# A change to a kernel

A Trainium2 kernel in Tile. Each change is traced through the code before it is run; then its result is given, and at the end why.

## The inputs

From the reference program:

~~~python
D_MODEL = 1024
BATCH = 1
SEQ = 2048
DEPTH = 1
CHUNK = 64
Q_BLOCK = 128
MEM_LEN = 256
EPS = 1e-6
MLA_HEADS = 4
MLA_Q_RANK = 256
MLA_KV_RANK = 128
MLA_NOPE = 64
MLA_ROPE = 32
MLA_V = 128
ROPE_THETA = 10000.0
FOX_HEADS = 4
FOX_DIM = 64
CHK_HEADS = 4
CHK_DIM = 64
CHK_LEFT = 8
BAND = (CHK_LEFT + 1) * CHUNK
REL_MAX = 128
REL_SIZE = (CHUNK - 1) + REL_MAX + 1
A_WIDTH = MLA_HEADS * MLA_V
B_WIDTH = FOX_HEADS * FOX_DIM
C_WIDTH = CHK_HEADS * CHK_DIM
MIX_WIDTH = A_WIDTH + B_WIDTH + C_WIDTH
IN_SIZES = (MLA_Q_RANK, MLA_KV_RANK, MLA_ROPE,
            B_WIDTH, B_WIDTH, B_WIDTH, FOX_HEADS,
            C_WIDTH, C_WIDTH, C_WIDTH)
IN_WIDTH = sum(IN_SIZES)
IN_SPLIT_POINTS = tuple(int(v) for v in np.cumsum(IN_SIZES)[:-1])
CROSS_HEADS = 4
CROSS_DIM = 128
CROSS_WIDTH = CROSS_HEADS * CROSS_DIM
FFN_HIDDEN = ((-(-(8 * D_MODEL) // 3) + 255) // 256) * 256
kernel_name = 'hybrid_mla_fox_chunkrel_block'
_drawn_inputs = setup_inputs
def setup_inputs(seed: int = 0) -> dict:
    key = jax.random.key(seed)
    ks = jax.random.split(key, 24)
    def nrm(k, shape, fan_in):
        return jax.random.normal(k, shape, jnp.float32) * (fan_in ** -0.5)
    def gain(k, shape):
        return 1.0 + 0.05 * jax.random.normal(k, shape, jnp.float32)
    L = DEPTH
    return {
        'x': jax.random.normal(ks[0], (BATCH, SEQ, D_MODEL), jnp.float32),
        'mem': jax.random.normal(ks[1], (BATCH, MEM_LEN, D_MODEL), jnp.float32),
        'norm_mix': gain(ks[2], (L, D_MODEL)),
        'w_in': nrm(ks[3], (L, D_MODEL, IN_WIDTH), D_MODEL),
        'q_norm': gain(ks[4], (L, MLA_Q_RANK)),
        'w_uq': nrm(ks[5], (L, MLA_Q_RANK, MLA_HEADS * (MLA_NOPE + MLA_ROPE)), MLA_Q_RANK),
        'kv_norm': gain(ks[6], (L, MLA_KV_RANK)),
        'w_ukv': nrm(ks[7], (L, MLA_KV_RANK, MLA_HEADS * (MLA_NOPE + MLA_V)), MLA_KV_RANK),
        'f_bias': jax.random.uniform(ks[8], (L, FOX_HEADS), jnp.float32, minval=1.0, maxval=4.0),
        'rel_bias': 0.3 * jax.random.normal(ks[9], (L, CHK_HEADS, REL_SIZE), jnp.float32),
        'out_norm': gain(ks[10], (L, MIX_WIDTH)),
        'w_o': nrm(ks[11], (L, MIX_WIDTH, D_MODEL), MIX_WIDTH),
        'norm_cross': gain(ks[12], (L, D_MODEL)),
        'norm_mem': gain(ks[13], (L, D_MODEL)),
        'w_cq': nrm(ks[14], (L, D_MODEL, CROSS_WIDTH), D_MODEL),
        'w_ckv': nrm(ks[15], (L, D_MODEL, 2 * CROSS_WIDTH), D_MODEL),
        'w_co': nrm(ks[16], (L, CROSS_WIDTH, D_MODEL), CROSS_WIDTH),
        'norm_ffn': gain(ks[17], (L, D_MODEL)),
        'w_gu': nrm(ks[18], (L, D_MODEL, 2 * FFN_HIDDEN), D_MODEL),
        'w_down': nrm(ks[19], (L, FFN_HIDDEN, D_MODEL), FFN_HIDDEN),
        'final_norm': gain(ks[20], (D_MODEL,)),
    }
def setup_inputs(seed=0):
    import zlib
    import numpy as np
    out = dict(_drawn_inputs(seed))
    spreads = {}
    factors = {'norm_cross': 8.0, 'norm_mem': 8.0, 'norm_ffn': 8.0}
    for name, (base, spread) in spreads.items():
        noise = np.random.default_rng([zlib.crc32(name.encode()), seed]).standard_normal(out[name].shape)
        drawn = base * np.exp(spread * noise) if base else spread * noise
        out[name] = jnp.asarray(drawn.astype(out[name].dtype))
    for name, factor in factors.items():
        out[name] = (out[name] * factor).astype(out[name].dtype)
    return out
~~~

## The kernel

This version passes the check below. Parts that the changes do not touch are left out, as marked.

~~~python
from contextlib import ExitStack
import concourse.bass as bass
import concourse.tile as tile
from concourse import mybir
from concourse.masks import make_identity
from concourse._compat import with_exitstack
F32 = mybir.dt.float32
F32R = mybir.dt.float32r
BF16 = mybir.dt.bfloat16
AF = mybir.ActivationFunctionType
ALU = mybir.AluOpType
PSUM = bass.MemoryType.PSUM
P = 128
S = 2048
D = 1024
KT = D // P
MEM = 256
EPS = 1e-6
NCH = 4
CH = 512
# ... lines 21 to 27 left out
def kernel_body(ctx: ExitStack, tc: tile.TileContext, a: dict, out: bass.AP, dbg=None):
    nc = tc.nc
    dbg = dbg or {}
    def f32(ap):
        return ap.bitcast(F32)
    def pool(es, name, **k):
        return es.enter_context(tc.tile_pool(name=name, bufs=1, reuse_waits="tile", **k))
# ... lines 35 to 38 left out
    s_mqn = [[scratch([2, P, CH], f"s_mqn{m}_{c}") for c in range(NCH)] for m in range(2)]
    s_mqr = [scratch([2, P, CH], f"s_mqr{c}") for c in range(NCH)]
    s_mk = [[scratch([2, P, CH], f"s_mk{m}_{c}") for c in range(NCH)] for m in range(2)]
    s_kpe = [scratch([2, 32, CH], f"s_kpe{c}") for c in range(NCH)]
    s_mv = [scratch([2, CH, 512], f"s_mv{c}") for c in range(NCH)]
    s_qk = [[scratch([2, P, CH], f"s_qk{m}_{c}") for c in range(NCH)] for m in range(8)]
    s_fcv = [scratch([CH, 8, P], f"s_fcv{c}") for c in range(NCH)]
    s_cum = scratch([2, 2, 4, 16, P], "s_cum")
    s_ck = scratch([2, P, 4, MEM], "s_ck")
    s_cv = scratch([2, P, 2, 512], "s_cv")
    s_y = [scratch([CH, D], f"s_y{c}") for c in range(NCH)]
    s_x2 = [scratch([CH, D], f"s_x2_{c}") for c in range(NCH)]
    s_x3 = [scratch([CH, D], f"s_x3_{c}") for c in range(NCH)]
    s_h2 = [scratch([CH, D], f"s_h2_{c}") for c in range(NCH)]
    s_h3 = [scratch([CH, D], f"s_h3_{c}") for c in range(NCH)]
    s_g = [[scratch([P, HALF], f"s_g{i}_{f}") for f in range(NF)] for i in range(2)]
    nc.scalar.preload_act_table_set("natural_log_exp_and_others")
    const = pool(ctx, "const")
    sp = pool(ctx, "small")
    ident = const.tile([P, P], F32, name="ident")
    make_identity(nc, ident)
    ident2 = const.tile([P, 64], F32, name="ident2")
    nc.vector.tensor_add(ident2, ident[:, 0:64], ident[:, 64:128])
    mask_d = const.tile([P, CH], F32, name="mask_d")
    nc.gpsimd.memset(mask_d, 0.0)
    nc.gpsimd.affine_select(out=mask_d[:, CH - P:CH], in_=mask_d[:, CH - P:CH], pattern=[[-1, P]],
                            compare_op=ALU.is_ge, fill=BIG, base=0, channel_multiplier=1)
    gains = const.tile([P, 48], F32, name="gains")
# ... lines 67 to 85 stand in the diff
            seq += [(lh, rh), (lh, rl), (ll, rh)]
        n = len(seq)
        for i, (l, r) in enumerate(seq):
# ... lines 89 to 110 stand in the diff
            nc.vector.tensor_scalar(out=dst[:, lo:hi], in0=src[:, lo:hi], scalar1=rs[:, i:i + 1],
                                    scalar2=nt[:, i:i + 1], op0=ALU.mult, op1=ALU.mult)
    def transpose_split(hts, goff, hpool, ppool, tag, bufs, ptag="tp", pbufs=2):
        steps, r = transpose_steps(hts, goff, hpool, ppool, tag, bufs, ptag, pbufs)
        for f in steps:
            f()
        return r
    def transpose_steps(hts, goff, hpool, ppool, tag, bufs, ptag="tp", pbufs=2):
        hs, ls = [], []
        n = len(hts) * P
        def one(kt):
            ps = ppool.tile([P, CH], F32, name="tr_ps", tag=ptag, bufs=pbufs)
            for t, ht in enumerate(hts):
                nc.tensor.transpose(ps[:, t * P:(t + 1) * P], ht[:, kt * P:(kt + 1) * P], ident)
            g = gains[:, goff + kt:goff + kt + 1]
            th = hpool.tile([P, n], F32R, name="trh", tag=tag + "h", bufs=bufs)
            tl = hpool.tile([P, n], F32R, name="trl", tag=tag + "l", bufs=bufs)
            nc.scalar.mul(th, ps[:, 0:n], g)
            nc.vector.scalar_tensor_tensor(out=tl, in0=ps[:, 0:n], scalar=g, in1=f32(th),
                                           op0=ALU.mult, op1=ALU.subtract)
            hs.append(th)
            ls.append(tl)
        return [lambda kt=kt: one(kt) for kt in range(KT)], (hs, ls)
    def split(raw, hi, lo):
        nc.vector.tensor_copy(hi, raw)
        nc.gpsimd.tensor_sub(lo, raw, f32(hi))
    def split_ps(ps, hi, lo):
        nc.scalar.copy(hi, ps)
        nc.vector.tensor_sub(lo, ps, f32(hi))
    with ExitStack() as es:
        xp = pool(es, "p1x")
        op = pool(es, "p1o")
        hp = pool(es, "p1h")
        wp = pool(es, "p1w")
# ... lines 145 to 189 stand in the diff
        def store2(dst, sh, sl, rows=P):
            nc.sync.dma_start(dst[0], f32(sh[0:rows, :]))
            nc.sync.dma_start(dst[1], f32(sl[0:rows, :]))
        def block0(c, hT, w):
            hh, hl = hT
# ... lines 195 to 212 stand in the diff
            sink = cst[:, c * 4:c * 4 + 4, 1, :]
            kp = op.tile([P, 4, 32], F32, name="kp", tag="kp", bufs=2)
            tab = op.tile([P, 2, CH], F32, name="tab", tag="tab", bufs=1)
            nc.sync.dma_start(tab, a["ropeT"][:, :, c * CH:(c + 1) * CH].rearrange("i p n -> p i n"))
            cT = []
            def rope_k():
                t1 = op.tile([P, 4, 16], F32, name="t1", tag="t1", bufs=2)
                t2 = op.tile([P, 4, 16], F32, name="t2", tag="t2", bufs=2)
                x1, x2 = kr[:, :, 0:16], kr[:, :, 16:32]
# ... lines 222 to 229 left out
            def turn_c(j):
                ps = pp.tile([P, CH], F32, name="cTp", tag="tp", bufs=2)
                for t in range(4):
                    nc.tensor.transpose(ps[:, t * P:(t + 1) * P], cn[t][:, j * P:(j + 1) * P], ident)
                g = gains[:, G_Q + j:G_Q + j + 1]
                th = op.tile([P, CH], F32R, name="cTh", tag=f"cTh{j}", bufs=1)
                tl = op.tile([P, CH], F32R, name="cTl", tag=f"cTl{j}", bufs=1)
                nc.scalar.mul(th, ps, g)
                nc.vector.scalar_tensor_tensor(out=tl, in0=ps, scalar=g, in1=f32(th), op0=ALU.mult, op1=ALU.subtract)
                cT.append((th, tl))
            def turn_k():
                ps = pp.tile([P, CH], F32, name="kpT", tag="tp", bufs=2)
                for t in range(4):
                    nc.tensor.transpose(ps[0:32, t * P:(t + 1) * P], kp[:, t, :], ident)
                sh, sl = stage("kpT")
                split_ps(ps[0:32, :], sh[0:32, :], sl[0:32, :])
                store2(s_kpe[c], sh, sl, 32)
            def queries(m):
                ps = pp.tile([P, CH], F32, name="m2", tag="m2", bufs=3)
                mm3(ps, [((uqh[:, k, m, :], uql[:, k, m, :]), cT[k]) for k in range(2)])
                sh, sl = stage("st")
                split_ps(ps, sh, sl)
                store2(s_mqn[m][c], sh, sl)
            rr = []
            def rope_q():
                for m in range(2):
                    ps = pp.tile([P, CH], F32, name="m2", tag="m2", bufs=3)
                    mm3(ps, [((uqh[:, k, 2 + m, :], uql[:, k, 2 + m, :]), cT[k]) for k in range(2)])
                    r = op.tile([P, CH], F32, name="r", tag=f"r{m}", bufs=1)
                    nc.vector.tensor_mul(r, ps, tab[:, m, :])
                    rr.append(r)
                nc.vector.tensor_add(rr[0], rr[0], rr[1])
            def rope_q2():
                sh, sl = stage("st")
                nc.scalar.copy(sh, rr[0])
                nc.gpsimd.tensor_sub(sl, rr[0], f32(sh))
                store2(s_mqr[c], sh, sl)
            def keys(m):
                ps = pp.tile([P, CH], F32, name="m2", tag="m2", bufs=3)
                mm3(ps, [((ukh[:, m * P:(m + 1) * P], ukl[:, m * P:(m + 1) * P]), cT[2])])
                sh, sl = stage("st")
                split_ps(ps, sh, sl)
                store2(s_mk[m][c], sh, sl)
            def vals(t):
                ts = slice(t * P, (t + 1) * P)
                ps = pp.tile([P, CH], F32, name="m2", tag="m2", bufs=3)
                mm3(ps, [((cT[2][0][:, ts], cT[2][1][:, ts]), (ukh[:, 256:768], ukl[:, 256:768]))])
                sh, sl = stage("st")
                split_ps(ps, sh, sl)
                store2([s_mv[c][i, t * P:(t + 1) * P, :] for i in range(2)], sh, sl)
            return ([rope_k] + [lambda j=j: turn_c(j) for j in range(3)] + [turn_k]
                    + [rope_q, lambda: queries(0), lambda: queries(1), rope_q2]
                    + [lambda m=m: keys(m) for m in range(2)]
                    + [lambda t=t: vals(t) for t in range(4)])
        def block1(c, hT, w, t):
            hh, hl = hT
            ts = slice(t * P, (t + 1) * P)
            ps = pp.tile([P, CH], F32, name="mm", tag="mm", bufs=3)
# ... lines 288 to 295 stand in the diff
            def tile_(m):
                ms = slice(m * P, (m + 1) * P)
# ... lines 298 to 309 stand in the diff
            fp = op
            fb = fp.tile([P, 4], F32, name="fb")
            nc.scalar.dma_start(fb, a["f_bias"].partition_broadcast(P).rearrange("p o f -> p (o f)"))
            wa = fp.tile([P, 420], F32, name="fwa", tag="ck", bufs=2)
            wb = fp.tile([P, 420], F32, name="fwb", tag="ck", bufs=2)
            z, e, u, v = (wa[:, 64 * i:64 * i + 64].rearrange("p (t h) -> p t h", h=4) for i in range(4))
            nc.vector.tensor_add(z, lf, fb.unsqueeze(1).broadcast_to([P, 16, 4]))
            nc.vector.tensor_scalar(out=u, in0=z, scalar1=-1.0, scalar2=None, op0=ALU.mult)
            nc.vector.tensor_tensor(out=v, in0=z, in1=u, op=ALU.min)
            nc.scalar.activation(e, v, AF.Exp)
            nc.vector.tensor_scalar(out=u, in0=e, scalar1=1.0, scalar2=None, op0=ALU.add)
            nc.vector.tensor_scalar(out=v, in0=u, scalar1=-1.0, scalar2=None, op0=ALU.add)
            nc.vector.tensor_sub(v, e, v)
            nc.scalar.activation(e, u, AF.Ln)
            nc.vector.reciprocal(u, u)
            nc.vector.tensor_mul(v, v, u)
# ... lines 326 to 333 stand in the diff
            zf = z.rearrange("p t h -> p (t h)")
            p1 = pp.tile([P, CH], F32, name="fg1", tag="m2", bufs=3)
            nc.tensor.matmul(p1[:, 0:64], tri, zf, start=True, stop=True)
            p2 = pp.tile([P, CH], F32, name="fg2", tag="m2", bufs=3)
            nc.tensor.matmul(p2[:, 0:64], ones, zf, start=True, stop=True)
            nc.vector.tensor_copy(e, p2[:, 0:64].rearrange("p (t h) -> p t h", h=4))
            nc.vector.memset(u[:, 0, :], 0.0)
# ... lines 341 to 346 left out
            p3 = pp.tile([P, CH], F32, name="fg3", tag="m2", bufs=3)
            nc.tensor.transpose(p3[0:64, 0:P], v.rearrange("p t h -> p (t h)"), ident)
            ch, cl = wa[0:64, 256:384], wb[0:64, 256:384]
            split_ps(p3[0:64, 0:P], ch.bitcast(F32R), cl.bitcast(F32R))
            for m in range(2):
                for i, x in enumerate((ch, cl)):
                    if m:
                        nc.vector.tensor_scalar(out=x, in0=x, scalar1=-1.0, scalar2=None, op0=ALU.mult)
                    nc.sync.dma_start(s_cum[m, i].rearrange("h t p -> (h t) p"), x)
        def merge(main, side):
            n = len(main)
            for i, f in enumerate(main):
# ... lines 359 to 381 stand in the diff
            merge(b1[4:8] + block23(2, c0, hT[c0], w2), side)
# ... lines 383 to 403 stand in the diff
            ts = slice(t * P, (t + 1) * P)
# ... lines 405 to 411 stand in the diff
        scp = pool(es, "asc")
        ptp = pool(es, "ap")
        bp = pool(es, "ab")
        pp = pool(es, "app", space=PSUM)
        class Unit:
            pass
        def qt(name, tag, bufs):
            p = bp if tag[0] == "c" or tag == "vb" else qp
            return p.tile([P, CH], F32R, name=name, tag=tag, bufs=bufs)
        KV = {}
        def prep(kind, h, g):
            u = Unit()
            u.kind, u.h, u.g = kind, h, g
            if kind == "M":
# ... lines 426 to 428 left out
                hs = slice((h % 2) * 64, (h % 2) * 64 + 64)
                for i, (q, k, v) in enumerate(((u.qa, ka, va), (u.qb, kb, vb))):
                    nc.sync.dma_start(f32(q[0:64, :]), s_mqn[h // 2][g][i, hs, :])
                    nc.sync.dma_start(f32(q[64:96, :]), s_mqr[g][i, h * 32:(h + 1) * 32, :])
                    nc.sync.dma_start(f32(k[0:64, :]), s_mk[h // 2][g][i, hs, :])
# ... lines 434 to 436 left out
                nc.sync.dma_start(f32(u.qa[96:100, :]), s_mask[0:4, :])
                nc.sync.dma_start(f32(ka[96:100, :]), s_mask[4:8, :])
# ... lines 439 to 441 left out
            hs = slice((h % 2) * 64, (h % 2) * 64 + 64)
            qs = [s_qk[m0 + h // 2][g][i, hs, :] for i in range(2)]
            ks = [s_qk[m0 + 2 + h // 2][g][i, hs, :] for i in range(2)]
# ... lines 445 to 469 left out
        BT = {}
        def bias_tab(h):
# ... lines 472 to 474 left out
            nc.scalar.mul(bt, bt, -1.0)
# ... lines 476 to 478 left out
        def scores(u):
            kind, h, g = u.kind, u.h, u.g
            u.p = []
            u.l = sp.tile([P, 4], F32, name="l", tag="l", bufs=4)
            u.w0 = []
            steps = []
            late = []
            def plan(t):
                i = 4 * g + t
                qs = slice(t * P, (t + 1) * P)
# ... lines 489 to 492 left out
                def piece(done, n, first):
                    if first:
# ... lines 495 to 498 left out
                        u.p.append(v.pt)
                        u.w0.append(k0)
                        v.m = sp.tile([P, 4], F32, name="m", tag="m", bufs=8)
                    ps = pp.tile([P, CH], F32, name="s", tag="s", bufs=3)
                    b = 0
                    while b < n:
# ... lines 505 to 507 left out
                        ks = slice(o * P, (o + run) * P)
# ... lines 509 to 528 left out
                    else:
                        b0 = (k0 - (i - 4) + done) * P
                        add = mask_d[:, CH - w:CH] if kind == "F" else BT[h][:, b0:b0 + w]
# ... lines 532 to 535 left out
                def exp():
                    nc.scalar.activation(v.pt[:, 0:nk * P], v.pt[:, 0:nk * P], AF.Exp, bias=v.prev, scale=-1.0,
                                         accum_out=u.l[:, t:t + 1])
# ... lines 539 to 552 left out
        def values(u):
# ... lines 554 to 559 left out
            st = Unit()
# ... lines 561 to 564 left out
            def tr(b):
                t0, t1 = cover(b)
                ps = pp.tile([P, CH], F32, name="tp", tag="tp", bufs=4)
# ... lines 568 to 570 left out
                hi = ptp.tile([P, CH], F32R, name="pth", tag="pth", bufs=6)
                lo = ptp.tile([P, CH], F32R, name="ptl", tag="ptl", bufs=6)
# ... lines 573 to 583 left out
            def pv(b):
                hi, lo, cs = pts.pop(b)
                kv = KV[kind, h, b // 4]
                vs = slice((b % 4) * P, (b % 4 + 1) * P)
                if b == blocks[0]:
                    st.ps = pp.tile([P, CH], F32, name="pv", tag="pv", bufs=1)
# ... lines 590 to 596 left out
            def fin():
# ... lines 598 to 601 left out
                ps = pp.tile([P, CH], F32, name="tp", tag="tp", bufs=4)
# ... lines 603 to 612 left out
                c0 = h * P if kind == "M" else (512 if kind == "F" else 768) + h * 64
# ... lines 614 to 638 left out
        held = [o for o in order if o[0] == "C"][-2:]
# ... lines 640 to 645 left out
        for _, s in scores(units[0]):
# ... lines 647 to 668 left out
    with ExitStack() as es:
        xp = pool(es, "ox")
        wp = pool(es, "ow")
        hp = pool(es, "oh")
        rp = pool(es, "or")
        pp = pool(es, "opp", space=PSUM)
        def loadw(src, tag, bufs, k):
            n = src.shape[1]
            th = wp.tile([P, n], F32R, name="wh_", tag=tag + "h", bufs=bufs)
            tl = wp.tile([P, n], F32R, name="wl_", tag=tag + "l", bufs=bufs)
# ... lines 679 to 683 left out
        def load_wq(k):
            th, tl = wqp.tile([P, 512], F32R, name=f"wqh{k}"), wqp.tile([P, 512], F32R, name=f"wql{k}")
# ... lines 686 to 689 left out
        def load_y(c):
            hts = []
            for t in range(2):
                yt = xp.tile([P, D], F32, name="yt", tag="yt", bufs=3)
                nc.sync.dma_start(yt, s_y[c // 2][(c % 2) * 256 + t * P:(c % 2) * 256 + (t + 1) * P, :])
                ht = xp.tile([P, D], F32, name="yht", tag="ht", bufs=4)
# ... lines 696 to 702 left out
        for c in range(8):
            hh, hl = yT.pop(c)
# ... lines 705 to 712 left out
            for t in range(2):
                ts = slice(t * P, (t + 1) * P)
                r0 = c * 256 + t * P
# ... lines 716 to 720 left out
                    ps = pp.tile([P, CH], F32, name="mm", tag="mm", bufs=6)
# ... lines 722 to 724 left out
                ht = rp.tile([P, D], F32, name="xh", tag="xh", bufs=2)
                rms_rows(xt, [(0, D)], ht, sp)
                nc.scalar.dma_start(s_h2[c // 2][rr, :], ht)
    with ExitStack() as es:
        xp = pool(es, "cx")
        hp = pool(es, "ch")
        ap_ = pool(es, "ca")
        rp = pool(es, "cr")
        wp = pool(es, "cw")
        pp = pool(es, "cpp", space=PSUM)
        def load_x2(c):
            hts = []
            for t in range(4):
                ht = xp.tile([P, D], F32, name="ht", tag="ht", bufs=4)
# ... lines 739 to 743 left out
        def cq(h, xT):
            hs = slice(h * P, (h + 1) * P)
# ... lines 746 to 751 left out
        def soft(h, q):
# ... lines 753 to 756 left out
            for t in range(4):
                ts = slice(t * P, (t + 1) * P)
# ... lines 759 to 763 left out
                nc.scalar.activation(pt[:, t, :], pt[:, t, :], AF.Exp, bias=m[:, t:t + 1], scale=-1.0,
                                     accum_out=l[:, t:t + 1])
# ... lines 766 to 769 left out
        def val(h, pt):
            hs = slice(h * P, (h + 1) * P)
# ... lines 772 to 786 left out
        def outp(c, oT, t):
            ts = slice(t * P, (t + 1) * P)
# ... lines 789 to 796 left out
            ht = rp.tile([P, D], F32, name="xh", tag="xh", bufs=2)
            rs, nt = rms_scale(xt, [(0, D)], ht, sp)
# ... lines 799 to 801 left out
        xT = turn(load_x2(0))
# ... lines 803 to 805 left out
        for k in range(4):
            r = rp.tile([P, D], F32, name="wraw", tag="x3", bufs=3)
            nc.sync.dma_start(r, a["w_co"][0][k * P:(k + 1) * P, :])
            wc.append((wp.tile([P, D], F32R, name=f"wch{k}"), wp.tile([P, D], F32R, name=f"wcl{k}")))
# ... lines 810 to 812 left out
        for c in range(NCH):
            if c + 1 < NCH:
                hts = load_x2(c + 1)
# ... lines 816 to 826 left out
            if c + 1 < NCH:
                xT = turn(hts)
# ... lines 829 to 834 left out
    with ExitStack() as es:
        xp = pool(es, "fx")
        hp = pool(es, "fh")
        wp = pool(es, "fw", side="right")
        gp = pool(es, "fg")
        hp2 = pool(es, "fh2")
        pp = pool(es, "fpp", space=PSUM)
        w_gu = a["w_gu"][0].rearrange("(k p) n -> p k n", p=P)
        def load_h(c):
            hts = []
            for t in range(4):
                ht = xp.tile([P, D], F32, name="ht", tag="ht", bufs=8)
# ... lines 847 to 851 left out
            return tuple(hb.tile([P, CH], F32R, name=f"b{n}_{j}{x}", tag=f"b{n}_{j}{x}", bufs=1) for x in "hl")
# ... lines 853 to 857 left out
        def blocks(h1, h2):
            B = {}
            lo, hi = slice(0, 512), slice(512, 1024)
# ... lines 861 to 867 left out
            def turn(n, rows):
                B[n] = [bt(n, j) for j in range(4)]
                for j in range(4):
                    ps = pp.tile([P, CH], F32, name="tp", tag="tp", bufs=2)
                    for t in range(4):
                        nc.tensor.transpose(ps[:, t * P:(t + 1) * P], rows[t][:, j * P:(j + 1) * P], ident)
                    nc.scalar.copy(B[n][j][0], ps)
                    nc.vector.tensor_sub(B[n][j][1], ps, f32(B[n][j][0]))
            def after1():
                turn("11", [h[:, lo] for h in h1])
                for t in range(4):
                    nc.gpsimd.tensor_add(h1[t][:, lo], h1[t][:, lo], t3[t])
            def after2():
                turn("21", [h[:, hi] for h in h1])
                for t in range(4):
                    nc.gpsimd.tensor_sub(h1[t][:, hi], h1[t][:, hi], h1[t][:, lo])
            return B, {"p1": after1, "p5": lambda: turn("t1", [h[:, lo] for h in h2]), "p2": after2,
                       "p6": lambda: turn("t2", [h[:, lo] for h in h1]), "p7": lambda: turn("t3", t3),
                       "p3": lambda: turn("22", [h[:, hi] for h in h2]),
                       "p4": lambda: turn("t4", [h[:, hi] for h in h1])}
        def prep_w(f):
            r = []
            for o in (0, FF):
                x = wp.tile([P, 2, CH], F32, name="graw", tag="graw", bufs=3)
                nc.sync.dma_start(x.rearrange("p i (k n) -> p (i k) n", n=P), w_gu[:, :, o + f * P:o + (f + 1) * P])
                r.append(x)
            a11, a12, a21, a22 = r[0][:, 0, :], r[0][:, 1, :], r[1][:, 0, :], r[1][:, 1, :]
            def ws(name):
                return wp.tile([P, CH], F32, name=name, tag=name, bufs=1)
# ... lines 897 to 902 left out
            for i, x in enumerate((a11, s1, a12, s2, s3, s4, a22)):
                t = tuple(wp.tile([P, CH], F32R, name="aw" + y, tag="aw" + y, bufs=5) for y in "hl")
                split2(x, t, i % 3)
                res.append(t)
            return res
        def block(ps, w, b):
            mm3(ps, [((w[0][:, j * P:(j + 1) * P], w[1][:, j * P:(j + 1) * P]), b[j]) for j in range(4)])
        def gated(half, f, B, after):
            a11, s1, a12, s2, s3, s4, a22 = prep_w(f)
            def acc(name):
                return pp.tile([P, CH], F32, name=name, tag="g", bufs=6)
# ... lines 914 to 917 left out
            nc.scalar.copy(p1, ps)
# ... lines 919 to 922 left out
            nc.scalar.copy(z5, ps)
# ... lines 924 to 955 left out
        for st in stages.values():
            st()
        for half in range(2):
            for f in range(NF):
                after = {}
                if f == NF - 3 and half == 0:
                    nB, nafter = blocks(load_h(2), load_h(3))
                if f == NF - 1 and half == 0:
                    after = nafter
                gated(half, f, B, after)
# ... lines 966 to 973 stand in the diff
        fgain = xp.tile([P, D], F32, name="fgain")
        acc = [xp.tile([P, D], F32, name=f"acc{t}") for t in range(16)]
        def load_f(f):
            g = rp.tile([P, S], F32, name="graw", tag="graw", bufs=2)
            for i in range(2):
                nc.sync.dma_start(g[:, i * HALF:(i + 1) * HALF], s_g[i][f])
            w = rp.tile([P, D], F32, name="draw", tag="draw", bufs=2)
            nc.sync.dma_start(w, a["w_down"][0][f * P:(f + 1) * P, :])
            return g, w
        def split_w(w, eng):
            wh = wp.tile([P, D], F32R, name="wdh", tag="wdh", bufs=4)
            wl = wp.tile([P, D], F32R, name="wdl", tag="wdl", bufs=4)
            nc.vector.tensor_copy(wh, w)
            eng.tensor_sub(wl, w, f32(wh))
            return wh, wl
        def split_c(g, c, eng):
            cs = slice(c * CH, (c + 1) * CH)
            gh = gp.tile([P, CH], F32R, name="gh", tag="gh", bufs=14)
            gl = gp.tile([P, CH], F32R, name="gl", tag="gl", bufs=14)
            nc.scalar.copy(gh, g[:, cs])
            eng.tensor_sub(gl, g[:, cs], f32(gh))
            return gh, gl
        for f0 in range(0, NF, GRP):
            raw = [load_f(f) for f in range(f0, f0 + GRP)]
            engs = (nc.vector, nc.gpsimd) if f0 == 0 else (nc.gpsimd, nc.gpsimd)
            ws = [split_w(w, engs[0]) for _, w in raw]
            gs = [[] for _ in raw]
            for c in range(NCH):
                for i, (g, _) in enumerate(raw):
                    gs[i].append(split_c(g, c, engs[i % 2]))
# ... lines 1004 to 1008 left out
            for t in range(16):
                ts = slice((t % 4) * P, (t % 4 + 1) * P)
                last = f0 + GRP == NF
                if last:
                    ss = sp.tile([P, 2], F32, name="ss", tag="ss", bufs=4)
                    junk = xp.tile([P, 512], BF16, name="junk", tag="junk", bufs=2)
                for n in range(2):
                    ns = slice(n * 512, (n + 1) * 512)
                    ps = pp.tile([P, CH], F32, name="dn", tag="dn", bufs=6)
                    mm3(ps, [((g[t // 4][0][:, ts], g[t // 4][1][:, ts]), (w[0][:, ns], w[1][:, ns])) for g, w in ops])
                    nc.vector.tensor_add(acc[t][:, ns], ps, acc[t][:, ns])
                    if last:
                        nc.scalar.activation(junk, acc[t][:, ns], AF.Square, accum_out=ss[:, n:n + 1])
                if last:
                    v = sp.tile([P, 1], F32, name="v", tag="v", bufs=4)
                    rs = sp.tile([P, 1], F32, name="rs", tag="rs", bufs=4)
                    nt = sp.tile([P, 1], F32, name="nt", tag="nt", bufs=4)
                    nc.vector.tensor_add(v, ss[:, 0:1], ss[:, 1:2])
                    nc.scalar.activation(rs, v, AF.Sqrt, bias=epsc, scale=1.0 / D)
                    nc.vector.tensor_scalar(out=v, in0=v, scalar1=-0.5 / D, scalar2=-0.5 * EPS, op0=ALU.mult,
                                            op1=ALU.add)
                    nc.vector.reciprocal(rs, rs)
                    nc.vector.tensor_scalar(out=nt, in0=rs, scalar1=rs, scalar2=v, op0=ALU.mult, op1=ALU.mult)
                    nc.vector.tensor_scalar(out=rs, in0=nt, scalar1=1.5, scalar2=rs, op0=ALU.add, op1=ALU.mult)
                    ot = xp.tile([P, D], F32, name="ot", tag="ot", bufs=3)
                    for n in range(2):
                        ns = slice(n * 512, (n + 1) * 512)
                        if n == 0 and t < 15:
                            nc.scalar.mul(ot[:, ns], acc[t][:, ns], rs)
                            nc.gpsimd.tensor_mul(ot[:, ns], ot[:, ns], fgain[:, ns])
                        else:
                            nc.vector.scalar_tensor_tensor(out=ot[:, ns], in0=acc[t][:, ns], scalar=rs,
                                                           in1=fgain[:, ns], op0=ALU.mult, op1=ALU.mult)
                        nc.sync.dma_start(out[t * P:(t + 1) * P, ns], ot[:, ns])
_INS = ["x", "mem", "f_bias", "w_o", "w_cq", "w_ckv", "w_co", "norm_ffn", "w_gu", "w_down", "final_norm"]
def _arrays(inputs):
    import numpy as np
    arrays = {n: np.ascontiguousarray(inputs[n]) for n in _INS}
# ... lines 1047 to 1055 stand in the diff
    w = np.asarray(inputs["w_uq"])[0].reshape(256, 4, 96)
    arrays["w_uq"] = np.ascontiguousarray(np.concatenate(
        [w[:, :, 0:64].reshape(256, 256), w[:, :, 64:96].reshape(256, P),
         np.concatenate([w[:, :, 80:96], w[:, :, 64:80]], axis=2).reshape(256, P)], axis=1))
    w = np.asarray(inputs["w_ukv"])[0].reshape(P, 4, 192)
    arrays["w_ukv"] = np.ascontiguousarray(np.concatenate(
        [w[:, :, 0:64].reshape(P, 256), w[:, :, 64:192].reshape(P, 512)], axis=1))
    mask = np.zeros((8, CH), np.float32)
# ... lines 1064 to 1066 left out
    arrays["mask_rows"] = mask
    pos = np.arange(S, dtype=np.float32)
    inv = np.float32(10000.0) ** (-np.arange(0, 32, 2, dtype=np.float32) / np.float32(32))
    ang = pos[:, None] * inv[None, :]
    cos, sin = np.cos(ang), np.sin(ang)
    arrays["ropeT"] = np.ascontiguousarray(np.stack(
        [np.tile(np.concatenate([cos.T, cos.T]), (4, 1)), np.tile(np.concatenate([-sin.T, sin.T]), (4, 1))]
    ).astype(np.float32))
    ck = np.stack([cos, sin], axis=1).astype(np.float32).reshape(16, P, 2, 16)
    arrays["ropeK"] = np.ascontiguousarray(ck.transpose(1, 0, 2, 3))
    return arrays
def kernel(**inputs):
    import numpy as np
# ... lines 1080 to 1082 left out
    arrays = _arrays(inputs)
    aps = {n: nc.dram_tensor(f"in_{n}_dram", v.shape, mybir.dt.from_np(v.dtype), kind="ExternalInput").ap()
           for n, v in arrays.items()}
    o = nc.dram_tensor("out_0_dram", (1, S, D), F32, kind="ExternalOutput").ap()
    with tile.TileContext(nc) as tc:
        kernel_body(tc, aps, o[0])
    r = _run(nc, [{f"in_{n}_dram": v for n, v in arrays.items()}], core_ids=[0])
    return r.results[0]["out_0_dram"]
~~~

## The check

Each version is built for the chip and then run in the instruction-level simulator with its race detector on. The run must end, and the outputs must be finite and agree with the reference within bounds. A version can fail by a data race, a semaphore race, a deadlock, NaN or inf, wrong values, a read of memory that it has not written, or a refusal by the build. The simulator fills memory that was never written with NaN and refuses most reads of bytes that still belong to an earlier tile. Tile gives a tile its slot at its first write; tiles of one tag take their slots in the order in which the code first writes them, while other ready work may be reordered; a deadlock over slots is found when the kernel is built. The race detector takes semaphore waits and drains, with what follows from them, as order. Queue order serves between TensorE's matmuls and transposes, except in the row-tile case below; on another engine it does not order a compute instruction's write after an earlier compute instruction's read, whatever the distance. It also counts as data races, when nothing orders them, two engines on one PSUM bank and 32-partition quadrant, reads included; two matmuls from different row tiles of one tiling mode into one bank and quadrant; and two Pool instructions in which different Q7 cores both read or both write the same 16 partitions, the cores being counted from each operand's start partition. A wait on an engine's compute instruction covers its earlier compute instructions. Most reads of SBUF or PSUM bytes last written under another tensor's name are refused, padding included.

## Change 1, to the kernel above

~~~diff
--- before.py
+++ after.py
@@ -67,19 +67,7 @@
     G_MIX, G_OUT, G_CROSS, G_MEM, G_Q, G_KV = 0, 8, 16, 24, 32, 34
     lf = const.tile([P, 16, 4], F32, name="lf")
     s_mask = scratch([8, CH], "s_mask")
-    with ExitStack() as es:
-        g0 = pool(es, "g0", side="right")
-        g0p = pool(es, "g0p", space=PSUM)
-        graw = g0.tile([35, P], F32, name="graw")
-        nc.scalar.dma_start(graw, a["gains"])
-        mrow = g0.tile([8, CH], F32, name="mrow")
-        nc.scalar.dma_start(mrow, a["mask_rows"])
-        mrnd = g0.tile([8, CH], F32R, name="mrnd")
-        nc.gpsimd.tensor_copy(mrnd, mrow)
-        nc.scalar.dma_start(s_mask, f32(mrnd))
-        gps = g0p.tile([P, 48], F32, name="gps")
-        nc.tensor.transpose(gps[:, 0:35], graw, ident[0:35, 0:35])
-        nc.vector.tensor_copy(gains[:, 0:35], gps[:, 0:35])
+    nc.scalar.dma_start(gains[:, 0:35], a["gains"])
     def mm3(ps, pairs, start=True, stop=True):
         seq = []
         for (lh, ll), (rh, rl) in pairs:
@@ -89,22 +77,25 @@
             nc.tensor.matmul(ps, l, r, start=start and i == 0, stop=stop and i == n - 1)
     epsc = const.tile([P, 1], F32, name="epsc")
     nc.vector.memset(epsc, EPS)
-    def rms_scale(src, segs, junk, small):
-        n = len(segs)
-        ss = small.tile([P, 4], F32, name="rms_ss", tag="rms_ss", bufs=4)
-        rs = small.tile([P, 4], F32, name="rms_rs", tag="rms_rs", bufs=4)
-        nt = small.tile([P, 4], F32, name="rms_nt", tag="rms_nt", bufs=4)
-        for i, (lo, hi) in enumerate(segs):
-            nc.scalar.activation(junk[:, lo:hi], src[:, lo:hi], AF.Square, accum_out=ss[:, i:i + 1])
-        for i, (lo, hi) in enumerate(segs):
-            nc.scalar.activation(rs[:, i:i + 1], ss[:, i:i + 1], AF.Ln, bias=epsc, scale=1.0 / (hi - lo))
-            nc.vector.tensor_scalar(out=nt[:, i:i + 1], in0=ss[:, i:i + 1], scalar1=-0.5 / (hi - lo),
-                                    scalar2=-0.5 * EPS, op0=ALU.mult, op1=ALU.add)
+    def rms_newton(ss, sizes):
+        n = len(sizes)
+        rs = sp.tile([P, 4], F32, name="rms_rs", tag="rms_rs", bufs=4)
+        nt = sp.tile([P, 4], F32, name="rms_nt", tag="rms_nt", bufs=4)
+        runs = [(0, n)] if len(set(sizes)) == 1 else [(i, i + 1) for i in range(n)]
+        for i, j in runs:
+            nc.scalar.activation(rs[:, i:j], ss[:, i:j], AF.Ln, bias=epsc, scale=1.0 / sizes[i])
+            nc.vector.tensor_scalar(out=nt[:, i:j], in0=ss[:, i:j], scalar1=-0.5 / sizes[i], scalar2=-0.5 * EPS,
+                                    op0=ALU.mult, op1=ALU.add)
         nc.scalar.activation(rs[:, 0:n], rs[:, 0:n], AF.Exp, scale=-0.5)
         nc.vector.tensor_mul(nt[:, 0:n], nt[:, 0:n], rs[:, 0:n])
         nc.vector.tensor_mul(nt[:, 0:n], nt[:, 0:n], rs[:, 0:n])
         nc.vector.tensor_scalar(out=nt[:, 0:n], in0=nt[:, 0:n], scalar1=1.5, scalar2=None, op0=ALU.add)
         return rs, nt
+    def rms_scale(src, segs, junk, small):
+        ss = small.tile([P, 4], F32, name="rms_ss", tag="rms_ss", bufs=4)
+        for i, (lo, hi) in enumerate(segs):
+            nc.scalar.activation(junk[:, lo:hi], src[:, lo:hi], AF.Square, accum_out=ss[:, i:i + 1])
+        return rms_newton(ss, [hi - lo for lo, hi in segs])
     def rms_rows(src, segs, dst, small, junk=None):
         rs, nt = rms_scale(src, segs, dst if junk is None else junk, small)
         for i, (lo, hi) in enumerate(segs):
@@ -145,45 +136,74 @@
         stp = pool(es, "p1st")
         pp = pool(es, "p1p", space=PSUM)
         BLK = [420, 512, 512, 512]
+        def load_wk(b, k):
+            wh = wp.tile([P, 512], F32R, name=f"wh{b}", tag="wh", bufs=11)
+            wl = wp.tile([P, 512], F32R, name=f"wl{b}", tag="wl", bufs=11)
+            wr = wp.tile([P, 512], F32, name=f"wr{b}", tag="wr", bufs=2)
+            o = BLK[b] if b < 4 else 512
+            c0 = sum(BLK[:b]) if b < 4 else (b - 4) * 512
+            src = a["w_in"] if b < 4 else a["w_ckv"][0]
+            nc.sync.dma_start(wr[:, 0:o], src[k * P:(k + 1) * P, c0:c0 + o])
+            nc.vector.tensor_copy(wh[:, 0:o], wr[:, 0:o])
+            eng = nc.gpsimd if k % 2 else nc.vector
+            eng.tensor_sub(wl[:, 0:o], wr[:, 0:o], f32(wh[:, 0:o]))
+            return wh, wl
         def load_block(b):
-            w = []
-            for k in range(KT):
-                wh = wp.tile([P, 512], F32R, name=f"wh{b}", tag="wh", bufs=11)
-                wl = wp.tile([P, 512], F32R, name=f"wl{b}", tag="wl", bufs=11)
-                wr = wp.tile([P, 512], F32, name=f"wr{b}", tag="wr", bufs=4)
-                o = BLK[b] if b < 4 else 512
-                c0 = sum(BLK[:b]) if b < 4 else (b - 4) * 512
-                src = a["w_in"] if b < 4 else a["w_ckv"][0]
-                nc.sync.dma_start(wr[:, 0:o], src[k * P:(k + 1) * P, c0:c0 + o])
-                nc.vector.tensor_copy(wh[:, 0:o], wr[:, 0:o])
-                eng = nc.gpsimd if k % 2 else nc.vector
-                eng.tensor_sub(wl[:, 0:o], wr[:, 0:o], f32(wh[:, 0:o]))
-                w.append((wh, wl))
-            return w
-        def load_x(c, src=None, n=4):
-            hts = []
+            return [load_wk(b, k) for k in range(KT)]
+        def load_x(c, src=None, n=CH, goff=G_MIX):
+            hs, ls = [], []
+            def one(k):
+                r = xp.tile([P, CH], F32, name="xr", tag="xr", bufs=6)
+                nc.sync.dma_start(r[:, 0:n], (a["xT"] if src is None else src)[k * P:(k + 1) * P, c * CH:c * CH + n])
+                th = hp.tile([P, n], F32R, name="hTh", tag="hTh", bufs=16)
+                tl = hp.tile([P, n], F32R, name="hTl", tag="hTl", bufs=16)
+                g = gains[:, goff + k:goff + k + 1]
+                nc.scalar.mul(th, r[:, 0:n], g)
+                nc.vector.scalar_tensor_tensor(out=tl, in0=r[:, 0:n], scalar=g, in1=f32(th), op0=ALU.mult,
+                                               op1=ALU.subtract)
+                hs.append(th)
+                ls.append(tl)
+            return [lambda k=k: one(k) for k in range(KT)], (hs, ls)
+        rcol = op.tile([P, 18], F32, name="rcol")
+        ones = op.tile([P, P], F32, name="ones")
+        nc.gpsimd.memset(ones, 1.0)
+        def stats(c, src=None, n=4):
+            ss = sp.tile([P, 4], F32, name="ss", tag="rms_ss", bufs=4)
             for t in range(n):
-                r0 = c * CH + t * P
-                ht = xp.tile([P, D], F32, name="ht", tag="ht", bufs=5)
+                ht = xp.tile([P, D], F32, name="ht", tag="ht", bufs=2)
+                r0 = c * CH + t * P if src is None else t * P
                 nc.sync.dma_start(ht, (a["x"][0] if src is None else src)[r0:r0 + P, :])
-                rms_rows(ht, [(0, D)], ht, sp, xp.tile([P, D], BF16, name="junk", tag="junk", bufs=1))
-                hts.append(ht)
-            return hts
-        def turn_x(hts, goff=G_MIX):
-            return transpose_steps(hts, goff, hp, pp, "hT", 16, pbufs=2)
+                nc.scalar.activation(ht, ht, AF.Square, accum_out=ss[:, t:t + 1])
+            rs, nt = rms_newton(ss, [D] * n)
+            nc.vector.tensor_mul(rcol[:, c * 4:c * 4 + n], rs[:, 0:n], nt[:, 0:n])
+        def spread_rows(c, n=4):
+            ps = pp.tile([P, CH], F32, name="rb", tag="tp", bufs=2)
+            for t in range(n):
+                dg = op.tile([P, P], F32, name="dg", tag="dg", bufs=2)
+                nc.gpsimd.tensor_scalar(out=dg, in0=ident, scalar1=rcol[:, c * 4 + t:c * 4 + t + 1], scalar2=None,
+                                        op0=ALU.mult)
+                nc.tensor.matmul(ps[:, t * P:(t + 1) * P], ones, dg, start=True, stop=True)
+            rb = op.tile([P, CH], F32, name="rb", tag="rb", bufs=2)
+            nc.scalar.copy(rb[:, 0:n * P], ps[:, 0:n * P])
+            return rb
         def mla_weights():
-            r1 = xp.tile([P, 2, 4, P], F32, name="r1", tag="ht", bufs=5)
+            r1 = xp.tile([P, 2, 4, P], F32, name="r1", tag="ht", bufs=2)
             nc.sync.dma_start(r1, a["w_uq"].rearrange("(k p) (m n) -> p k m n", p=P, n=P))
             uqh = op.tile([P, 2, 4, P], F32R, name="uqh")
             uql = op.tile([P, 2, 4, P], F32R, name="uql")
             split(r1, uqh, uql)
-            r2 = xp.tile([P, 768], F32, name="r2", tag="ht", bufs=5)
+            r2 = xp.tile([P, 768], F32, name="r2", tag="ht", bufs=2)
             nc.sync.dma_start(r2, a["w_ukv"])
             ukh = op.tile([P, 768], F32R, name="ukh")
             ukl = op.tile([P, 768], F32R, name="ukl")
             split(r2, ukh, ukl)
             return uqh, uql, ukh, ukl
         cst = op.tile([P, 16, 2, 16], F32, name="cst")
+        def round_masks():
+            mr = xp.tile([8, 2, CH], F32, name="mr", tag="ht", bufs=2)
+            nc.sync.dma_start(mr[:, 0, :], a["mask_rows"])
+            nc.vector.tensor_copy(mr[:, 1, :].bitcast(F32R), mr[:, 0, :])
+            nc.sync.dma_start(s_mask, mr[:, 1, :])
         def stage(name, w=CH):
             return (stp.tile([P, w], F32R, name=name + "h", tag="sth", bufs=3),
                     stp.tile([P, w], F32R, name=name + "l", tag="stl", bufs=3))
@@ -195,18 +215,30 @@
             n = 420
             kr = op.tile([P, 4, 32], F32, name="kr", tag="kr", bufs=2)
             cn = []
+            def pair(k, t):
+                ts = slice(t * P, (t + 1) * P)
+                return (hh[k][:, ts], hl[k][:, ts]), (w[k][0][:, 0:n], w[k][1][:, 0:n])
             def tile_(t):
-                ts = slice(t * P, (t + 1) * P)
                 ps = pp.tile([P, CH], F32, name="mm", tag="mm", bufs=3)
-                mm3(ps[:, 0:n], [((hh[k][:, ts], hl[k][:, ts]), (w[k][0][:, 0:n], w[k][1][:, 0:n])) for k in range(KT)])
+                mm3(ps[:, 0:n], [pair(k, t) for k in range(KT)])
+                finish(t, ps)
+            def first():
+                ps = [pp.tile([P, CH], F32, name="mm", tag="mm", bufs=3) for _ in range(3)]
+                ps.append(pp.tile([P, CH], F32, name="m2", tag="m2", bufs=3))
+                for k in range(KT):
+                    for t in range(4):
+                        mm3(ps[t][:, 0:n], [pair(k, t)], start=k == 0, stop=k == KT - 1)
+                for t in range(4):
+                    finish(t, ps[t])
+            def finish(t, ps):
                 ck = op.tile([P, 420], F32, name="ck", tag="ck", bufs=2)
-                nc.scalar.copy(ck, ps[:, 0:n])
+                nc.scalar.mul(ck, ps[:, 0:n], rcol[:, c * 4 + t:c * 4 + t + 1])
                 cq = op.tile([P, 384], F32, name="cq", tag="cq", bufs=4)
                 rms_rows(ck, [(0, 256), (256, 384)], cq, sp)
                 nc.gpsimd.tensor_copy(kr[:, t, :], ck[:, 384:416])
                 nc.gpsimd.tensor_copy(lf[:, c * 4 + t, :], ck[:, 416:420])
                 cn.append(cq)
-            return [lambda t=t: tile_(t) for t in range(4)], (kr, cn)
+            return ([lambda t=t: tile_(t) for t in range(4)] if c else [first]), (kr, cn)
         def mla(c, kr, cn, mw):
             uqh, uql, ukh, ukl = mw
             cosk = cst[:, c * 4:c * 4 + 4, 0, :]
@@ -288,8 +320,10 @@
             mm3(ps, [((hh[k][:, ts], hl[k][:, ts]), w[k]) for k in range(KT)])
             sv = stp.tile([P, 8, P], F32R, name="sv", tag="sv", bufs=1)
             psv = ps.rearrange("p (h n) -> p h n", n=64)
-            nc.scalar.copy(sv[:, :, 0:64], psv)
-            nc.vector.tensor_sub(sv[:, :, 64:128], psv, f32(sv[:, :, 0:64]))
+            rc = rcol[:, c * 4 + t:c * 4 + t + 1]
+            nc.scalar.mul(sv[:, :, 0:64], psv, rc)
+            nc.vector.scalar_tensor_tensor(out=sv[:, :, 64:128], in0=psv, scalar=rc, in1=f32(sv[:, :, 0:64]),
+                                           op0=ALU.mult, op1=ALU.subtract)
             nc.sync.dma_start(s_fcv[c][t * P:(t + 1) * P, :, :], f32(sv))
         def block23(b, c, hT, w):
             hh, hl = hT
@@ -298,12 +332,11 @@
                 ps = pp.tile([P, CH], F32, name="mm", tag="mm", bufs=3)
                 mm3(ps, [((w[k][0][:, ms], w[k][1][:, ms]), (hh[k], hl[k])) for k in range(KT)])
                 sh, sl = stage("st")
-                if m < 2:
-                    nc.scalar.mul(sh, ps, -0.125)
-                    nc.vector.scalar_tensor_tensor(out=sl, in0=ps, scalar=-0.125, in1=f32(sh),
-                                                   op0=ALU.mult, op1=ALU.subtract)
-                else:
-                    split_ps(ps, sh, sl)
+                r = op.tile([P, CH], F32, name="r", tag=f"r{m % 2}", bufs=1)
+                nc.vector.scalar_tensor_tensor(out=r, in0=ps, scalar=-0.125 if m < 2 else 1.0, in1=rb[c], op0=ALU.mult,
+                                               op1=ALU.mult)
+                nc.scalar.copy(sh, r)
+                nc.gpsimd.tensor_sub(sl, r, f32(sh))
                 store2(s_qk[(b - 2) * 4 + m][c], sh, sl)
             return [lambda m=m: tile_(m) for m in range(4)]
         def forget():
@@ -326,8 +359,7 @@
             nc.vector.tensor_add(e, e, v)
             nc.vector.tensor_scalar(out=z, in0=z, scalar1=0.0, scalar2=None, op0=ALU.min)
             nc.vector.tensor_sub(z, z, e)
-            tri, ones = wb[:, 0:P], wb[:, P:2 * P]
-            nc.gpsimd.memset(ones, 1.0)
+            tri = wb[:, 0:P]
             nc.gpsimd.memset(tri, 1.0)
             nc.gpsimd.affine_select(out=tri, in_=tri, pattern=[[1, P]], compare_op=ALU.is_ge, fill=0.0,
                                     base=0, channel_multiplier=-1)
@@ -359,23 +391,31 @@
                 f()
                 for g in side[len(side) * i // n:len(side) * (i + 1) // n]:
                     g()
-        st, h0 = turn_x(load_x(0))
+        rb = {}
+        st, h0 = load_x(0)
         hT = {0: h0}
-        merge(st, [])
-        w0 = load_block(0)
+        w0 = []
+        for k in range(KT):
+            st[k]()
+            w0.append(load_wk(0, k))
+        stats(0)
         mw = mla_weights()
+        round_masks()
         nc.scalar.dma_start(cst, a["ropeK"])
         for half in range(2):
             c0, c1 = 2 * half, 2 * half + 1
-            st, hT[c1] = turn_x(load_x(c1))
+            st, hT[c1] = load_x(c1)
             b0, r = block0(c0, hT[c0], w0)
             merge(b0, st)
+            stats(c1)
             w1 = load_block(1)
             side = mla(c0, *r, mw)
             b0, r = block0(c1, hT[c1], w0)
             b1 = [lambda c=c, t=t: block1(c, hT[c], w1, t) for c in (c0, c1) for t in range(4)]
             merge(b0 + b1[0:4], side)
             w2 = load_block(2)
+            for c in (c0, c1):
+                rb[c] = spread_rows(c)
             side = mla(c1, *r, mw)
             if half == 1:
                 side.append(forget)
@@ -383,21 +423,26 @@
             merge(block23(2, c1, hT[c1], w2), [])
             w3 = load_block(3)
             merge(block23(3, c0, hT[c0], w3), [])
-            st = []
             if half == 0:
-                st, hT[2] = turn_x(load_x(2))
+                st, hT[2] = load_x(2)
+                stats(2)
                 w0 = load_block(0)
             else:
-                st, hm = turn_x(load_x(0, a["mem"][0], 2), G_MEM)
+                st, hm = load_x(0, a["memT"], MEM, G_MEM)
+                stats(4, a["mem"][0], 2)
                 w4 = load_block(4)
             merge(block23(3, c1, hT[c1], w3), st)
         hh, hl = hm
+        rm = spread_rows(4, 2)
         for h in range(4):
             ps = pp.tile([P, CH], F32, name="mm", tag="mm", bufs=3)
             mm3(ps[:, 0:MEM], [((w4[k][0][:, h * P:(h + 1) * P], w4[k][1][:, h * P:(h + 1) * P]), (hh[k], hl[k]))
                                for k in range(KT)])
             sh, sl = stage("mk", MEM)
-            split_ps(ps[:, 0:MEM], sh, sl)
+            r = op.tile([P, CH], F32, name="r", tag=f"r{h % 2}", bufs=1)
+            nc.vector.tensor_mul(r[:, 0:MEM], ps[:, 0:MEM], rm[:, 0:MEM])
+            nc.scalar.copy(sh, r[:, 0:MEM])
+            nc.gpsimd.tensor_sub(sl, r[:, 0:MEM], f32(sh))
             store2([s_ck[i, :, h, :] for i in range(2)], sh, sl)
         w5 = load_block(5)
         for t in range(2):
@@ -405,7 +450,9 @@
             ps = pp.tile([P, CH], F32, name="m2", tag="m2", bufs=3)
             mm3(ps, [((hh[k][:, ts], hl[k][:, ts]), w5[k]) for k in range(KT)])
             sh, sl = stage("mv")
-            split_ps(ps, sh, sl)
+            rc = rcol[:, 16 + t:17 + t]
+            nc.scalar.mul(sh, ps, rc)
+            nc.vector.scalar_tensor_tensor(out=sl, in0=ps, scalar=rc, in1=f32(sh), op0=ALU.mult, op1=ALU.subtract)
             store2([s_cv[i, :, t, :] for i in range(2)], sh, sl)
     with ExitStack() as es:
         qp = pool(es, "aq")
@@ -966,8 +1013,8 @@
             B = nB
     with ExitStack() as es:
         rp = pool(es, "dr")
+        wp = pool(es, "dw")
         gp = pool(es, "dg")
-        wp = pool(es, "dw")
         xp = pool(es, "dx")
         pp = pool(es, "dpp", space=PSUM)
         GRP = 2
@@ -1047,9 +1094,11 @@
     u = np.arange(768)
     idx = np.clip(639 - u, -63, 128) + 63
     arrays["rel_ext"] = np.ascontiguousarray(np.tile(np.asarray(inputs["rel_bias"])[0][:, idx], (1, P)))
-    arrays["gains"] = np.concatenate([np.asarray(inputs[n])[0].reshape(-1, P) for n in
-                                      ("norm_mix", "out_norm", "norm_cross", "norm_mem", "q_norm",
-                                       "kv_norm")])
+    arrays["gains"] = np.ascontiguousarray(np.concatenate(
+        [np.asarray(inputs[n])[0].reshape(-1, P) for n in ("norm_mix", "out_norm", "norm_cross", "norm_mem", "q_norm",
+                                                           "kv_norm")]).T)
+    arrays["xT"] = np.ascontiguousarray(np.asarray(inputs["x"])[0].T)
+    arrays["memT"] = np.ascontiguousarray(np.asarray(inputs["mem"])[0].T)
     w = np.asarray(inputs["w_in"])[0]
     arrays["w_in"] = np.ascontiguousarray(np.concatenate(
         [w[:, i:j] for i, j in ((0, 416), (1184, 1188), (928, 1184), (1700, 1956), (416, 928), (1188, 1700))], axis=1))
~~~

### Trace

1. The diff by hunk.
 - Gains: one DMA fills `gains[:, 0:35]` from a host-transposed array. The temporary pools `g0` and `g0p` go, and the mask rounding moves.
 - `rms_newton` is split out of `rms_scale`; tags `rms_ss`, `rms_rs`, `rms_nt`.
 - Loading: `load_wk` (`wr` 4 to 2), `load_x` reading `xT` (tag `xr` 6, `hTh`/`hTl` 16), `stats` (tag `ht` 2, `rcol` [P,18]), `ones`, `spread_rows` (`tp`, `dg` 2, `rb` 2), `round_masks`.
 - `block0`: `first()` holds three `mm` banks and one `m2`; `finish` scales by `rcol`.
 - `block1` scales by `rcol`. `block23` gains `r` under tag `r{m % 2}`, bufs=1, in `op`.
 - `forget` takes `ones` from outside.
 - Driver: new order of loads, `stats`, `spread_rows`. Memory part: the same scaling, tags `r0`/`r1`.
 - Pools `dw` and `dg` swap; the host adds `xT`, `memT` and `gains.T`.

2. Gains. The rows number 8+8+8+8+2+1 = 35, transposed to [128, 35], matching `gains[:, 0:35]`. Offsets `G_MEM`=24, `G_Q`=32, `G_KV`=34 still index columns. Closed.

3. `rms_newton`. For sizes [1024]*4 the set has one member, so one run (0,4). For [256,128] there are two runs with their own scales. `rs` is exp(-0.5·ln(ss/n+eps)), and `nt` is (-0.5·(ss/n+eps))·rs²+1.5. `rs*nt` is the old result. `stats(4, ..., 2)` writes and reads columns 0:2 only. Closed.

4. Is `rcol` written before every read? `stats(0)` precedes `block0(0)`, `stats(c1)` precedes `block0(c1, ...)`, `stats(2)` runs at the end of half 0, and `stats(4)` fills columns 16:18 of 18 before `spread_rows(4, 2)`. Closed.

5. `spread_rows`. `dg` is ident times rcol per partition, so `ones.T @ dg` puts rcol[j] in column j on every partition. The four matmuls write disjoint 128-column parts of one bank, each with `start=True`. The Trainium skill's PSUM page says `first_mm` clears bits and not data, and none of them accumulates later. The scalar engine reads the bank, and GpSimd touches only SBUF. Closed.

6. `first()`. Three `mm` tiles and one `m2` tile occupy four banks. Each bank has its own group, with `start` at k=0 and `stop` at k=7, so interleaved groups never share a zero region. `merge([first], st)` has n=1, so all eight side steps follow it. Banks total 3+3+2 = 8. Closed.

7. Lazily filled lists. `hh`, `hl` are filled by `st`; chunk 0 is filled in the `for k` loop, chunk 1 in the merge with `b0`, chunk 2 in half 0's last merge. Each is filled before its closures run. `hTh` 16 holds two chunks; chunk 2 needs the slots of chunk 0, last read by `block23(3, c0, ...)`, emitted earlier. Closed.

8. `forget`. `ones` is the [P,P] tile set by the memset and never rewritten; `tri` is `wb[:, 0:P]`, and `cl` uses `wb[0:64, 256:384]`. No overlap. `round_masks` writes both halves of `mr` before reading them. Closed.

9. Space in phase 1: `xp` goes from 20+2 KiB to 12+8, `wr` drops 4 KiB, and `op` grows by about 5.6 KiB. There is no net growth. Closed.

10. The `r` tags. `rope_q` makes `r = op.tile([P, CH], F32, name="r", tag=f"r{m}", bufs=1)` for m=0,1 and keeps `rr[0]` live until `rope_q2`: `nc.scalar.copy(sh, rr[0])` and `nc.gpsimd.tensor_sub(sl, rr[0], f32(sh))`. `block23` now takes the same pool and tags: `r = op.tile([P, CH], F32, name="r", tag=f"r{m % 2}", bufs=1)`. Question: does a `block23` step fall between `rope_q` and `rope_q2`?

11. The merge `merge(b1[4:8] + block23(2, c0, hT[c0], w2), side)` has n=8. In half 0 `side` is `mla(c1)`: rope_k 0, turn_c 1-3, turn_k 4, rope_q 5, queries 6 and 7, rope_q2 8, keys 9-10, vals 11-14, so 15 steps. The bounds 15·(i+1)//8 are 1, 3, 5, 7, 9, 11, 13, 15.
 - i=3: last `block1`, then steps 5 and 6: `rope_q`, `queries(0)`.
 - i=4: `block23` m=0, then steps 7 and 8: `queries(1)`, `rope_q2`.
 So `block23` m=0 is emitted between `rope_q` and `rope_q2`, and asks for tag `r0`.

12. Can the scheduler get round it by running `rope_q2` earlier? The first write of the new `r0` is the vector `scalar_tensor_tensor(out=r, ...)`. It needs the only `r0` slot, which frees after the two reads in `rope_q2`. The first of these, `nc.scalar.copy(sh, rr[0])`, is also the first write of a `sth` tile. Tag `sth` is shared through `stage`, and its code order is: queries(0), `block23` m=0, queries(1), rope_q2. The `block23` entry's first write is `nc.scalar.copy(sh, r)`, which reads the new `r`. Tiles of one tag are first written in code order, so rope_q2's `sh` must wait for `block23`'s `sh`.
 The cycle: new `r0` waits for rope_q2's copy; that copy waits its turn in `sth` behind `block23`'s copy; that one waits for new `r0`. Three `sth` slots do not help, because the order binds and not the count.

13. Did the earlier code have this cycle? The old `block23` went from `ps` straight to `sh`, without an `r` tile, so tag `r0` had only `rope_q` as user. The cycle is new. In half 1 `side` has 16 steps and bounds 2, 4, 6, 8, 10: `rope_q` falls at i=2 and `rope_q2` after main[4], so the same cycle would recur.

14. The remaining places. The first merge of each half, `merge(b0 + b1[0:4], side)`, contains no `block23`. The memory loop uses `r0`/`r1` with no `rope_q` open. The `dw`/`dg` swap alters only pool order.

15. Weighing. Arithmetic, bank use and first writes hold. The slot cycle on `r0` and `sth` follows from the printed merge bounds on any schedule, and is met while slots are assigned at the build, before any simulated value. The forecast is a deadlock over slots, in half 0 at `block23(2, 0)` m=0.

Verdict before the run: it deadlocks (chance of passing: 4 in 100).

### Result

The version deadlocked.

~~~text
DeadlockException: Deadlock detected!
Tile hTh_2033 (needed by I-2035, InstActivation from kernel.py::161) is waiting for a slot of tag 'hTh' (without tag= or offset=, a tile's tag is its name) of pool 'p1h' (bufs=16); all of that tag's slots are held by hTh_237, hTh_249, hTh_261, hTh_273, hTh_285, hTh_297, hTh_309, hTh_321, hTh_553, hTh_559, hTh_565, hTh_571, hTh_577, hTh_583, hTh_589, hTh_595.
Tile dg_2991 (needed by I-2992, InstTensorScalarPtr from kernel.py::183) is waiting for a slot of tag 'dg' (without tag= or offset=, a tile's tag is its name) of pool 'p1o' (bufs=2); all of that tag's slots are held by dg_2985, dg_2988.
Tile xr_2166 (needed by I-2167, InstDMACopy from kernel.py::157) is waiting for a slot of tag 'xr' (without tag= or offset=, a tile's tag is its name) of pool 'p1x' (bufs=6); all of that tag's slots are held by xr_2031, xr_2037, xr_2076, xr_2082, xr_2121, xr_2127.
Tile ht_2414 (needed by I-2415, InstDMACopy from kernel.py::175) is waiting for a slot of tag 'ht' (without tag= or offset=, a tile's tag is its name) of pool 'p1x' (bufs=2); all of that tag's slots are held by ht_2408, ht_2411.
Tile r_1432 (needed by I-1433, InstTensorScalarPtr from kernel.py::336) is waiting for a slot of tag 'r0' of pool 'p1o' (bufs=1); all of that tag's slots are held by r_1380.
Tile tab_3015 (needed by I-3016, InstDMACopy from kernel.py::248) is waiting for a slot of tag 'tab' (without tag= or offset=, a tile's tag is its name) of pool 'p1o' (bufs=1); all of that tag's slots are held by tab_2478.
Tile wh3_1766 (needed by I-1770, InstTensorCopy from kernel.py::147) is waiting for a slot of tag 'wh' of pool 'p1w' (bufs=11); all of that tag's slots are held by wh2_1128, wh2_1134, wh2_1140, wh2_1146, wh2_1152, wh2_1158, wh2_1164, wh2_1170, wh3_1748, wh3_1754, wh3_1760.
Tile wr3_1780 (needed by I-1781, InstDMACopy from kernel.py::146) is waiting for a slot of tag 'wr' of pool 'p1w' (bufs=2); all of that tag's slots are held by wr3_1768, wr3_1774.
[cut]
~~~

## Trying a fix

Steps 10 to 13 found this fault. In the message, `r_1432` is the `r` of `block23`, refused tag `r0` because `r_1380`, the `rr[0]` of `rope_q`, holds its single slot. The other printed waits are likely downstream. `rope_q2` must be emitted directly after `rope_q`.

~~~diff
--- before.py
+++ after.py
@@ -311,5 +311,5 @@
                 store2([s_mv[c][i, t * P:(t + 1) * P, :] for i in range(2)], sh, sl)
             return ([rope_k] + [lambda j=j: turn_c(j) for j in range(3)] + [turn_k]
-                    + [rope_q, lambda: queries(0), lambda: queries(1), rope_q2]
+                    + [rope_q, rope_q2, lambda: queries(0), lambda: queries(1)]
                     + [lambda m=m: keys(m) for m in range(2)]
                     + [lambda t=t: vals(t) for t in range(4)])
~~~

In half 0 steps 5 and 6 of `side` both follow main[3]. In half 1 `rope_q` follows main[2] and `rope_q2` main[3], still before the first `block23` at main[4]. `r0` is then released by code emitted before the new request, and `sth` order agrees. The queries need only `cT`, and no bytes are added. The risk left is a second fault that the deadlock hid, in the new loads or in later simulation. Chance of passing: 86 in 100.

The patched version passed the check.

The run confirms that the reordered list clears the `r0` wait and uncovers no second fault; the patched version was not run on a chip. It cures the fault for the check and keeps the change whole, giving up the queries placed between the two rope steps. "Must be emitted directly after" is too strong: the rule asks only that `rope_q2` come before the first `block23` step that takes `r0`, and by the same rule a second `r0` slot would also break this cycle, though no such version was run. "Need only `cT`" is false: `queries` also reads `uqh` and `uql`.

## Why change 1 failed

The rule is the check's: Tile gives a slot at the first write, and tiles of one tag are first written in code order. With one slot, all readers of the old tile must be able to run before the newcomer's first write. Here `nc.scalar.copy(sh, rr[0])` could not, because its `sth` tile stood behind `block23`'s. The printed message does not name that half of the cycle.

In the kernel before change 1, `block23` used no `r` tile, so `r0` had only `rope_q` as user.

On a chip. The build stops while the instructions are being ordered, so no program exists and nothing reaches a chip.

The trace in hindsight. Steps 10 to 12 decided it, and the message's `r0` line bears them out. The bounds of step 11 recount correctly.

Step 14 is false in "The first merge of each half, `merge(b0 + b1[0:4], side)`": the first is `merge(b0, st)`, and that one is the second. Neither contains `block23`.

The result settles the `r0` wait. The `sth` order of step 12 is not printed in the message. Step 13's recurrence in half 1 was not shown by a run of its own; the patched version puts `rope_q2` before `block23` in both halves.

To carry over. When a change adds a tile under an existing tag, lay out the merged step order and see whether every slot of the tag may hold a tile that is still to be read. Then check whether any of those reads must wait, directly or through other instructions, for the newcomer, for instance because it first-writes a second shared tag after a write that depends on the newcomer.
